# A change to a kernel

A Trainium2 kernel in raw Bass. Each change is traced through the code before it is run; then its result is given, and at the end why.

## The inputs

From the reference program:

~~~python
D_MODEL = 2048
BATCH = 1
SEQ = 256
DEPTH = 1
DIFF_HEADS = 8
DIFF_D = 64
NSA_HEADS = 8
NSA_KV = 2
NSA_GROUP = NSA_HEADS // NSA_KV
NSA_DK = 128
NSA_DV = 128
CMP_LEN = 32
CMP_STRIDE = 16
CMP_HIDDEN = 256
SLC_LEN = 64
SLC_TOPK = 16
WINDOW = 512
N_BUCKETS = 32
MAX_DISTANCE = 128
D_FF = 5632
CONV_W = 3
Q_BLOCK = 128
EPS = 1e-6
NEG = -1e30
FORCE = 1e30
TINY = 1e-30
DIFF_QK = DIFF_HEADS * 2 * DIFF_D
DIFF_V = DIFF_HEADS * 2 * DIFF_D
NSA_Q = NSA_HEADS * NSA_DK
NSA_K = NSA_KV * NSA_DK
NSA_V = NSA_KV * NSA_DV
N_GATES = NSA_HEADS * 3
SPLIT_SIZES = (DIFF_QK, DIFF_QK, DIFF_V, NSA_Q, NSA_K, NSA_V, NSA_K, NSA_V, NSA_K, NSA_V, N_GATES)
IN_COLS = 2 * DIFF_QK + DIFF_V + NSA_Q + 3 * (NSA_K + NSA_V) + N_GATES
MIX_WIDTH = DIFF_HEADS * 2 * DIFF_D + NSA_HEADS * NSA_DV
N_MIXERS = 2
N_A_LAYERS = (DEPTH + N_MIXERS - 1) // N_MIXERS
N_B_LAYERS = DEPTH // N_MIXERS
HGRN_EXPAND = 128
HGRN_HEADS = D_MODEL // HGRN_EXPAND
HGRN_KEY_DIM = HGRN_HEADS * HGRN_EXPAND
def setup_inputs(seed=0):
    out = dict(first_inputs(seed))
    for name, value in second_inputs(seed + 1).items():
        if name != "x":
            out[name + "_2"] = value
    return out
def setup_inputs(seed=0):
    import zlib
    import numpy as np
    out = dict(_drawn_inputs(seed))
    spreads = {}
    factors = {'lambda_q2': 51.384,
     'cmp_pos_k': 8.0,
     'conv_b': 5.499,
     'hgrn_gnorm_2': 16.437,
     'norm_pre_mix_2': 3.585,
     'norm_post_mix_2': 4.931,
     'norm_pre_ffn_2': 4.331,
     'norm_post_ffn_2': 23.139}
    for name, (base, spread) in spreads.items():
        noise = np.random.default_rng([zlib.crc32(name.encode()), seed]).standard_normal(out[name].shape)
        drawn = base * np.exp(spread * noise) if base else spread * noise
        out[name] = __import__('jax').numpy.asarray(drawn.astype(out[name].dtype))
    for name, factor in factors.items():
        out[name] = (out[name] * factor).astype(out[name].dtype)
    return out
~~~

## The kernel

This version passes the check below. Parts that the changes do not touch are left out, as marked.

~~~python
import math
from contextlib import ExitStack
import concourse.bass as bass
from concourse import mybir
ALU = mybir.AluOpType
ACT = mybir.ActivationFunctionType
F32 = mybir.dt.float32
F32R = mybir.dt.float32r
U8 = mybir.dt.uint8
AX = mybir.AxisListType
P = 128
S = 256
NT = S // P
D = 2048
KT = D // P
GC = 512
CK = 2
RING = 4
CPG = KT // CK
F = 5632
FT = F // P
DCH = FT // CK
NG = D // GC
FG = F // GC
# ... lines 25 to 39 left out
TOEP = 3 * P - 1
N_BUCKETS = 32
HPG = GC // P
HJ = D // GC
HGRP = 5
RC = ((0, 0), (1, 0), (0, 1), (1, 1))
# ... lines 46 to 58 stand in the diff
        self.n, self.i, self.sg, self.j, self.m, self.last = n, i, sg, j, m, last
        self.summed = sg in S_SGS
def down_steps():
    steps = []
    for i in range(NPAIR):
        for p, sg in enumerate(DOWN_ORDER):
            m0 = 4 * (i * FG + p)
            for j in range(7 if sg in S_SGS else 4):
                q = S_RAW[j] if sg in S_SGS else j
                steps.append(Step(len(steps), i, sg, j, None if q is None else m0 + q, p == FG - 1))
    return steps
# ... lines 70 to 75 stand in the diff
FREED = {d.m: d.n for d in DOWN}
PAIR_END = [max(d.n for d in DOWN if d.i == i) + 1 for i in range(NPAIR)]
SUM_END = [max(d.n for d in DOWN if d.i == i and d.summed) + 1 for i in range(NPAIR)]
SUMS = {}
for d in DOWN:
    if d.summed and d.j == 0:
        SUMS[d.i, d.sg] = 4 * len(SUMS)
N_SUMS = 4 * len(SUMS)
SECOND = {d.m + 1: SUMS[d.i, d.sg] for d in DOWN if d.summed and d.j == 0}
SUM_AT = {d.n: d for d in DOWN if d.summed and d.j == 0}
T_KC, T_VC, T_DQ, T_DK, T_NQ, T_KS, T_KW = 0, 2, 4, 12, 20, 28, 30
def bass_two_blocks(nc, T):
    with ExitStack() as ctx:
        def sb(name, shape, dt=F32, where=ctx):
            return where.enter_context(nc.sbuf_tensor(name, shape, dt))
        made = {}
        def sem(name):
            if name not in made:
                made[name] = ctx.enter_context(nc.semaphore(name))
            return made[name]
# ... lines 96 to 102 stand in the diff
        rstd = sb("rstd", [P, 4, NT])
        prs = sb("prs", [P, 4, NT])
        prime = sb("prime", [P, 1])
        uprow = sb("uprow", [P, S])
        upones = sb("upones", [P, P])
        psq = sb("psq", [P, 4, NT, NG])
        edge = sb("edge", [P, 1])
        sb("pad256", [P, 64])
        with ExitStack() as r:
# ... lines 112 to 118 stand in the diff
            cvu = sb("cvu", [P, 4, S], where=r)
        with ExitStack() as r:
            sqj = sb("sqj", [P, D], where=r)
        with ExitStack() as r:
# ... lines 123 to 194 left out
            gnc = sb("gnc", [P, 1], where=r)
        sb("hold2", [P, NT * D + 2 * FT * S + 512])
        with ExitStack() as r:
# ... lines 198 to 208 stand in the diff
        n = g = m = 0
        for name, chunks, groups in (("in1", IN1 * CPG + 2 * CMP_CH, IN1), ("out1", NG * CPG, NG),
                                     ("up1", 2 * FG * CPG, 2 * FG), ("down1", N_DOWN, NG),
                                     ("in2", HJ * HGRP * CPG, HJ * HGRP), ("out2", NG * CPG, NG),
                                     ("up2", 2 * FG * CPG, 2 * FG), ("down2", N_DOWN, NG)):
            cb[name], gb[name], rb[name] = n, g, m
# ... lines 215 to 221 stand in the diff
                sp.wait_ge(lo_done, n - RING + 1)
            sp.dma_start(dst, src).then_inc(landed[s], 16)
        def split_hi(act, n, s, turn):
            act.wait_ge(landed[s], turn)
            if not (isinstance(n, int) and n < RING):
                act.wait_ge(chunk_used, n - RING + 1)
            act.activation(whi[:, s, :], raw[:, s, :], ACT.Copy).then_inc(hi_done, 1)
        def split_lo(dve, n, s):
            dve.wait_ge(hi_done, n + 1)
            dve.tensor_tensor(wlo[:, s, :], raw[:, s, :], whi[:, s, :].bitcast(F32),
                              ALU.subtract).then_inc(lo_done, 1)
        def products(pe, n, s, out, xhi, xlo, k0, nk, ready=None):
            pe.wait_ge(lo_done, n + 1)
            for k in range(CK):
                kt = k0 + k
                if ready:
                    pe.wait_ge(sem("pre_lo"), lo_ready(ready, kt))
# ... lines 239 to 244 left out
            mm.then_inc(chunk_used, 1)
        def part_banks(half, j):
            return acc[j] if half == 0 else tp[j][:, :, :].rearrange("p (n k) t -> p n (k t)", n=NT)
        def products_turned(pe, n, s, half, k0, ready=None, row=None):
            pe.wait_ge(lo_done, n + 1)
            for k in range(CK):
                kt = k0 + k
                if ready:
                    pe.wait_ge(sem("pre_lo"), lo_ready(ready, kt))
                for ct in range(4):
                    c, o = slice(k * GC + ct * P, k * GC + (ct + 1) * P), part_banks(half, ct // 2)
                    if row and k == 0 and ct == 3:
                        pe.wait_ge(row, NT + 2)
# ... lines 258 to 261 left out
            mm.then_inc(chunk_used, 1)
        def group(pe, g):
            if not (isinstance(g, int) and g < 2):
                pe.wait_ge(group_free, g - 1)
        def s_hi(act, ph, i, per, c):
            n = cb[ph] + c + i * per
            split_hi(act, n, c % RING, 16 * (rb[ph] // RING + c // RING + 1) + i * (16 * (per // RING)))
        def s_lo(dve, ph, i, per, c):
            split_lo(dve, cb[ph] + c + i * per, c % RING)
        def s_load(sp, ph, i, per, c, src, kk=CK):
            load(sp, cb[ph] + c + i * per, c % RING, src, kk)
        def w_tile(w, k0, col):
            return w[k0 * P:(k0 + CK) * P, bass.ds(col, GC)].rearrange("(k p) c -> p k c", p=P)
# ... lines 275 to 282 left out
        TAIL_HI, TAIL_LO = 7, 8
# ... lines 284 to 351 left out
        def sumsq_dve(dve, ph, k):
            dve.wait_ge(sem("pre_sq"), NT * (k + 1))
            dve.tensor_scalar(rstd[:, k, :], rstd[:, k, :], 1.0 / D, EPS, ALU.mult, ALU.add)\
# ... lines 355 to 373 stand in the diff
                for j in range(RING):
                    if t == 0:
                        pe.wait_ge(lo_done, n + j + 1)
                    s = (n + j) % RING
                    for kk in range(CK):
# ... lines 379 to 383 left out
                    if t:
                        mm.then_inc(chunk_used, 1)
                if t == 0:
                    mm.then_inc(sem("token0"), 1)
        def last_act(act, ph, k, t, end):
# ... lines 389 to 391 left out
            else:
                act.wait_ge(chunk_used, end)
            if ph in ub and t == 0:
                act.wait_ge(sem("pre_sums"), 4 * NPAIR * (DOWNS.index(ph) + 1))
                other = P7B
            elif ph in ub:
                act.wait_ge(group_free, gb[ph] + NG - 1)
# ... lines 399 to 401 left out
            act.wait_ge(sem("rest"), REST[ph] + (2 * t + 2 if ph in ub else 2))
            act.activation(prs[:, k, t:t + 1], psq[:, k, t, NG - 1:NG], ACT.Sqrt, scale=1.0 / D,
                           bias=prs[:, k, t:t + 1]).then_inc(sem("post_root"), 1)
        def rest_dve(dve, ph, k):
            dve.wait_ge(group_free, gb[ph] + NG - 1)
            dve.tensor_reduce(prs[:, k, :], psq[:, k, :, 0:NG - 1], AX.X, ALU.add).then_inc(sem("rest"), 1)
# ... lines 408 to 414 stand in the diff
            m = dve.tensor_tensor(ybuf[:, t, c], acc[(gb[ph] + NG - 1) % 2][:, t, :], gain, ALU.mult)
            m.then_inc(group_free if t else sem(f"{ph}_y"), 1)
        def unroot_dve(dve, ph, k, t):
# ... lines 418 to 420 left out
        def last_dve(dve, ph, k, gain_row, nxt):
# ... lines 422 to 425 left out
            s_lo(dve, nxt, 0, 0, 0)
            add(1, 0)
            s_lo(dve, nxt, 0, 0, 1)
            unroot_dve(dve, ph, k, 1)
# ... lines 430 to 436 stand in the diff
        P1B, P5B = tp[0][:, 0:2, :].rearrange("p a t -> p (a t)"), tp[0][:, 2:4, :].rearrange("p a t -> p (a t)")
        P6B, P7B = tp[1][:, 0:2, :].rearrange("p a t -> p (a t)"), tp[1][:, 2:4, :].rearrange("p a t -> p (a t)")
        def cols(ph, c):
            return acc[(gb[ph] + c) % 2]
# ... lines 441 to 446 left out
        def regular(pe, ph, d):
# ... lines 448 to 457 left out
            mm.then_inc(chunk_used, 1)
        def one_of_seven(pe, ph, d):
# ... lines 460 to 468 left out
            mm.then_inc(chunk_used, 1)
        def down_last(pe, ph, i, n, sg, nxt):
            pe.wait_ge(sem("pre_sums"), 4 * (NPAIR * DOWNS.index(ph) + i) + 4)
            for t, c in blocks_of(i, nxt):
                for r in range(2):
                    s = (n + 2 * c + r) % RING
                    if t == 0:
                        pe.wait_ge(lo_done, cb[ph] + n + 2 * c + r + 1)
                    for kk in range(CK):
# ... lines 478 to 481 left out
                        mm = pe.matmul(cols(ph, c)[:, t, :], xl, whi[:, s, w], start=False,
                                       stop=(r == 1 and kk == CK - 1), skip_group_check=True)
                    if t:
                        mm.then_inc(chunk_used, 1)
# ... lines 486 to 492 stand in the diff
                    group(pe, gb[ph] + 2 * d.i + RC[d.j][1])
                if d.summed and d.n == DOWN_FIRST_SUM:
                    pe.wait_ge(group_free, gb[ph])
                if d.summed and d.i == 0 and d.j == 0:
                    pe.wait_ge(sem("seven_parts"), len(S_SGS) * DOWNS.index(ph) + S_SGS.index(d.sg) + 1)
                if d.sg == DOWN_ORDER[-2] and d.j == 2:
                    pe.wait_ge(sem("pre_sums"), 4 * (NPAIR * DOWNS.index(ph) + d.i) + 2)
                if d.last:
                    if d.j == 0:
                        down_last(pe, ph, d.i, d.n, d.sg, nxt)
                else:
# ... lines 504 to 510 stand in the diff
                dve.tensor_tensor(ybuf[:, t, gg * GC:(gg + 1) * GC], a[:, t, :], gain_row[:, gg * GC:(gg + 1) * GC],
                                  ALU.mult).then_inc(sem(f"{ph}_y"), 1)
        def back_group_act(act, ph, k, i, gg):
            act.wait_ge(sem(f"{ph}_y"), i * 4 + (2 * gg + 2))
            a = cols(ph, gg)
            for t in range(NT):
# ... lines 517 to 530 stand in the diff
            dve.wait_ge(hi_done, cb[ph] + d.n + 1)
            dve.tensor_tensor(wlo[:, d.n % RING, :], source7(d), whi[:, d.n % RING, :].bitcast(F32),
# ... lines 533 to 548 stand in the diff
            if which == 4:
                dve.wait_ge(sem("sums"), s0 + 3)
                dve.tensor_tensor(b21, b21, b22, ALU.add).then_inc(sem("sums"), 1)
        def c1_act(act, ph, k, t, nxt):
            act.wait_ge(sem("pre_sums"), 4 * NPAIR * (DOWNS.index(ph) + 1))
            if t:
                act.wait_ge(chunk_used, cb[ph] + PAIR_END[NPAIR - 1] - 2)
            else:
                act.wait_ge(sem("down_c1"), DOWNS.index(ph) + 1)
            act.activation(P5B if t else P6B, cols(ph, 0)[:, t, :], ACT.Square, accum_out=psq[:, k, t, NG - 2:NG - 1])\
               .then_inc(sem("down_c1sq"), 1)
        def back_act(act, ph, k, nxt):
            for d in DOWN[TAIL_HI:]:
# ... lines 562 to 565 left out
                if d.n == SUM_END[d.i] - 3:
                    act.wait_ge(lo_done, cb[ph] + SUM_END[d.i] - 3)
                    act.activation(Q7, P1B, ACT.Copy).then_inc(sem("down_p1"), 1)
# ... lines 569 to 584 left out
        def sums_c2(dve, ph, i):
            at = NPAIR * DOWNS.index(ph) + i + 1
            dve.wait_ge(sem("down_p1"), at)
            dve.wait_ge(chunk_used, cb[ph] + SUM_END[i] - 1)
            dve.tensor_tensor(U7, P6B, Q7, ALU.subtract).then_inc(sem("combined"), 1)
            dve.wait_ge(sem("combined"), 4 * at - 3)
            dve.tensor_tensor(W7, U7, P5B, ALU.subtract).then_inc(sem("combined"), 1)
            dve.wait_ge(sem("combined"), 4 * at - 2)
            dve.tensor_tensor(cols(ph, 1)[:, 0, :], cols(ph, 1)[:, 0, :], W7, ALU.add).then_inc(sem("pre_sums"), 1)
            dve.tensor_tensor(V7, W7, P7B, ALU.subtract).then_inc(sem("combined"), 1)
            dve.wait_ge(sem("combined"), 4 * at - 1)
            dve.tensor_tensor(cols(ph, 1)[:, 1, :], cols(ph, 1)[:, 1, :], V7, ALU.add).then_inc(sem("pre_sums"), 1)
        def sums_c1(dve, ph, i):
            at = NPAIR * DOWNS.index(ph) + i + 1
            dve.wait_ge(chunk_used, cb[ph] + SUM_END[i] + 2)
            dve.tensor_tensor(cols(ph, 0)[:, 0, :], cols(ph, 0)[:, 0, :], Q7, ALU.add).then_inc(sem("pre_sums"), 1)
            dve.tensor_tensor(M7, P7B, U7, ALU.subtract).then_inc(sem("combined"), 1)
            dve.wait_ge(sem("combined"), 4 * at - 0)
            dve.tensor_tensor(cols(ph, 0)[:, 1, :], cols(ph, 0)[:, 1, :], M7, ALU.add).then_inc(sem("pre_sums"), 1)
        def down_rest(dve, ph, k, t):
            dve.wait_ge(sem("down_c1sq"), NT * DOWNS.index(ph) + t + 1)
            dve.tensor_reduce(prs[:, k, t:t + 1], psq[:, k, t, 0:NG - 1], AX.X, ALU.add).then_inc(sem("rest"), 1)
            dve.wait_ge(sem("rest"), REST[ph] + 2 * t + 1)
            dve.tensor_scalar(prs[:, k, t:t + 1], prs[:, k, t:t + 1], 1.0 / D, EPS, ALU.mult, ALU.add)\
# ... lines 609 to 619 stand in the diff
                    if d.n == n:
                        seven_dve(dve, ph, sg, step)
                if d.n + 1 in SUM_AT:
                    weight_sum(dve, ph, SUM_AT[d.n + 1], 1)
                for back, which in ((0, 3), (1, 2), (2, 4)):
                    if d.n - back in SUM_AT:
# ... lines 626 to 648 left out
            else:
# ... lines 650 to 660 left out
                unroot_dve(dve, ph, k, 1)
                for q in range(NG):
                    add(q, 1)
# ... lines 664 to 669 stand in the diff
                    dve.wait_ge(sem(f"{ph}_y"), NT * (NG - 1) + 1)
                elif q == NG - 1 and t == 1:
                    dve.wait_ge(group_free, gb[ph] + NG)
                dve.scalar_tensor_tensor(out=x[:, t, c], in0=ybuf[:, t, c], scalar=prs[:, k, t:t + 1],
# ... lines 674 to 676 left out
        def x_ready(ph):
            def wait(e, q, t=None):
                e.wait_ge(sem(f"{ph}_x"), 2 * q + 2 if t is None else 2 * t + q + 1)
            return wait
        BODY = 2 * CPG
        def up_load(sp, ph, w):
            def body(i):
                for c in range(BODY):
                    s_load(sp, ph, i, BODY, c, w_tile(w, CK * (c % CPG), i * GC + c // CPG * F))
            with sp.Fori(0, FG) as i:
                body(i)
        def up_pe(pe, ph, src_ready):
            def body(i, first):
                for c in range(BODY):
                    if c % CPG == 0 and not first:
                        group(pe, gb[ph] + c // CPG + i * 2)
                    if first:
                        lead_pe(pe, ph, c, x, src_ready)
                    if first and c == 0:
                        pe.wait_ge(group_free, gb[ph])
                    products_turned(pe, cb[ph] + c + i * BODY, c % RING, c // CPG, CK * (c % CPG),
                                    ph if first and c < CPG else None, sem(f"{ph}_row") if first and c == CPG else None)
                    if first and c == CPG - 1:
                        pe.wait_ge(sem(f"{ph}_row"), NT)
                        pe.wait_ge(sem("ones"), 2)
                        pe.matmul(tp[1][:, 2, :], upones[:, :], cvu[:, 0, :], start=True, stop=True)\
                          .then_inc(sem(f"{ph}_row"), 1)
# ... lines 704 to 706 left out
        def up_act(act, ph, b, x_sem, x_count):
            cv = (cvg, cvu)
            def low_part(i, half):
                act.wait_ge(chunk_used, cb[ph] + CPG * (half + 1) + i * BODY)
# ... lines 711 to 715 left out
            def centre(i, half):
                act.wait_ge(sem(f"{ph}_ut"), i * 2 + (half + 1))
                act.wait_ge(sem(f"{ph}_hid"), i + 1)
# ... lines 719 to 723 left out
            def nonlinear(i):
                act.wait_ge(sem(f"{ph}_conv0"), i * 8 + 8)
                act.activation(cvg[:, :, :], cvg[:, :, :], ACT.Silu if b else ACT.Gelu_apprx_tanh)\
                   .then_inc(sem(f"{ph}_nl"), 1)
            def body(i, first):
                for c in range(LEAD if first else 0, BODY):
                    if first:
                        lead_act(act, ph, c, 2 * b + 1)
                    s_hi(act, ph, i, BODY, c)
                    if c == 1 and not first:
                        nonlinear(i - 1)
                    if c == 3 and not first:
                        low_part(i - 1, 1)
                    if c == 7 and first:
                        sumsq_act(act, ph, 2 * b + 1, x_sem, x_count)
                    if c == 6 and not first:
                        centre(i - 1, 1)
                    if c == CPG + 3:
# ... lines 742 to 757 stand in the diff
            def evacuate(i, half):
                dve.wait_ge(sem(f"{ph}_low"), i * 4 + (2 * half + 2))
# ... lines 760 to 762 left out
                m.then_inc(group_free, 1)
            def scaled(i, half):
                dve.wait_ge(group_free, gb[ph] + half + 1 + i * 2)
                dve.tensor_tensor(ut[half][:, :, :], ut[half][:, :, :], bcast(uprow[:, :], 1, 4), ALU.mult)\
                   .then_inc(sem(f"{ph}_ut"), 1)
# ... lines 768 to 784 left out
            def body(i, first):
                for c in range(LEAD if first else 0, BODY):
                    if first:
                        lead_dve(dve, ph, c, 2 * b + 1, source)
                    s_lo(dve, ph, i, BODY, c)
                    if c == 7 and first:
                        sumsq_dve(dve, ph, 2 * b + 1)
                        dve.memset(edge[:, :], 0.0).then_inc(sem(f"{ph}_conv1"), 8)
                        row_scale()
                    if c == 4 and not first:
                        evacuate(i - 1, 1)
                    if c == 5 and not first:
                        scaled(i - 1, 1)
                    if c == 7 and not first:
                        convolve(i - 1, 1)
                    if c == CPG + 1 and first:
                        dve.wait_ge(sem(f"{ph}_row"), NT + 1)
                        dve.tensor_copy(uprow[:, :], tp[1][:, 2, :]).then_inc(sem(f"{ph}_row"), 1)
                    if c == CPG + 4:
                        if first:
                            dve.wait_ge(sem(f"{ph}_row"), NT + 2)
                        evacuate(i, 0)
                    if c == CPG + 5:
# ... lines 808 to 848 stand in the diff
            a21_a21 = bass.AP(tensor=f.tensor, offset=f.offset + P, ap=[part, [0, 2], [S, 2], [1, P]])
            a11_a12 = bass.AP(tensor=f.tensor, offset=f.offset, ap=[part, [2 * S, 2], [S, 2], [1, P]])
            return h, sums, a11_a22, a21_a21, a11_a12
        def seven_act(act, ph, i, step):
            j = S_SGS.index(i) + len(S_SGS) * DOWNS.index(ph)
            to = parts[S_SGS.index(i)]
# ... lines 855 to 890 stand in the diff
            return bass.AP(tensor=ap.tensor, offset=ap.offset, ap=a[:at] + [[0, n]] + a[at:])
        def strided(ap, dims):
            return bass.AP(tensor=ap.tensor, offset=ap.offset, ap=[list(ap.ap[0])] + [list(d) for d in dims])
        par_in, mix_in = sem("par_in"), sem("mix_in")
        def x_load(sp, quarters):
            for q in quarters:
                c = slice(q * GC, (q + 1) * GC)
                sp.dma_start(x[:, :, c], T["x"][0][:, c].rearrange("(n p) c -> p n c", p=P)).then_inc(sem(f"x_in{q}"), 16)
# ... lines 899 to 904 left out
        def mix_row_load(act):
            act.dma_start(pst[0:KT, 0, :], T["pre_mix_norm"].rearrange("a (r c) -> (a r) c", c=P)).then_inc(sem("mix_row"), 16)
        def x_half_load(sp):
            c = slice(0, 2 * P)
            sp.dma_start(x[:, :, c], T["x"][0][:, c].rearrange("(n p) c -> p n c", p=P)).then_inc(sem("x_half"), 16)
        def first_load(sp):
            w = w_tile(T["w_in"][0], 0, ORD1[0] * GC)
            sp.dma_start(raw[:, 0, 0:GC], w[:, 0, :]).then_inc(sem("half_in"), 16)
            c = slice(2 * P, GC)
            sp.dma_start(x[:, :, c], T["x"][0][:, c].rearrange("(n p) c -> p n c", p=P)).then_inc(sem("x_in0"), 16)
            sp.dma_start(raw[:, 0, GC:2 * GC], w[:, 1, :]).then_inc(landed[0], 16)
        def later_sp(sp):
            for j in range(3):
                sp.dma_start(pst[0:2 * FT, 1 + j, :], T["conv_w"][0, j].rearrange("(r c) -> r c", c=P)).then_inc(par_in, 16)
                sp.dma_start(pst[0:2 * FT, 5 + j, :], T["ffn_w_conv_2"][0, j].rearrange("(r c) -> r c", c=P)).then_inc(par_in, 16)
            sp.dma_start(pst[0:2 * FT, 4, :], T["conv_b"][0].rearrange("(r c) -> r c", c=P)).then_inc(par_in, 16)
            sp.dma_start(tabaug[0:N_BUCKETS, :], T["rel_bias"]).then_inc(par_in, 16)
            sp.dma_start(onehot[:, :], T["onehot"]).then_inc(par_in, 16)
        N_PAR = 9 * 16
        def setup_pool(pool):
# ... lines 925 to 932 left out
            pool.dma_start(wg[:, :, :], T["w_in"][0][:, G0:G0 + NGATE].rearrange("(k p) c -> p k c", p=P)).then_inc(mix_in, 16)
            for a, name in enumerate(("cmp_k_w2", "cmp_v_w2")):
                pool.dma_start(w2[:, a, :, :], T[name][0].rearrange("(k p) c -> p k c", p=P)).then_inc(mix_in, 16)
            pool.dma_start(cmask[:, :, :, :], T["cmask"]).then_inc(mix_in, 16)
            pool.dma_start(sub[:, :], bcast(T["diff_subln"][0], 0, P)).then_inc(mix_in, 16)
            for j, name in enumerate(("lambda_q1", "lambda_k1", "lambda_q2", "lambda_k2")):
                pool.dma_start(lam4[:, j, :], bcast(T[name][0], 0, P)).then_inc(mix_in, 16)
# ... lines 940 to 1053 left out
                s_load(sp, "out1", 0, 0, n, w_tile(T["w_out"][0], CK * PR1[q], g * GC))
        def x0_ready(pe, q):
            pe.wait_ge(sem(f"x_in{q}"), 16)
        def m1_pe(pe):
# ... lines 1058 to 1120 left out
            def hidden(n, c):
# ... lines 1122 to 1442 left out
        def m1_dve(dve):
# ... lines 1444 to 1518 left out
            def soft(u):
# ... lines 1520 to 1534 left out
                dve.scalar_tensor_tensor(out=scb[u % 2][:, :, 0:nk], in0=sc, scalar=(64 if diff else P) ** -0.5,
                                         in1=bcast(b, 1, 2), op0=ALU.mult, op1=ALU.add).then_inc(sem("m1_sb"), 1)
# ... lines 1537 to 1565 left out
            def normed(r):
# ... lines 1567 to 1572 left out
                dve.tensor_tensor(o, o, bcast(drs[:, :, hs], 3, P), ALU.mult).then_inc(sem("d_n"), 1)
                dve.wait_ge(sem("d_n"), r + 1)
                dve.tensor_tensor(o, o, bcast(bcast(sub[:, :], 1, nh), 1, NT), ALU.mult).then_inc(sem("m1_diff"), 1)
            def mix_lo(q):
                dve.wait_ge(sem("pre_hi"), lo_ready1(q))
                for k in range(2):
                    kt = 2 * PR1[q] + k
# ... lines 1580 to 1586 stand in the diff
                    dve.tensor_tensor(ybuf[:, t, g * GC:(g + 1) * GC], a[:, t, :], gbo1[:, g * GC:(g + 1) * GC],
                                      ALU.mult).then_inc(sem("out1_y"), 1)
            def softmaxes(m):
# ... lines 1590 to 1622 left out
            for half in range(2):
                c = slice(half * GC, (half + 1) * GC)
                dve.wait_ge(hi_done if half else sem("half_hi"), 1)
                dve.tensor_tensor(wlo[:, 0, c], raw[:, 0, c], whi[:, 0, c].bitcast(F32), ALU.subtract)\
                   .then_inc(lo_done if half else sem("half_lo"), 1)
# ... lines 1628 to 1659 left out
        Q_, FF, FB, V_, G_ = range(5)
# ... lines 1661 to 1792 left out
                s_load(sp, "out2", 0, 0, n, w_tile(T["hgrn_w_out_2"][0], CK * c, g * GC))
# ... lines 1794 to 1815 left out
        def m2_act(act):
            def evacuate(gi):
# ... lines 1818 to 1825 left out
                for t in range(NT):
                    dst = gs[:, t, :] if k == G_ else vt[:, t, :] if k == V_ else stg[:, k, t, :]
# ... lines 1828 to 1923 left out
        def m2_dve(dve):
            def op(i, k):
                up, se = sem("m2_up"), sem("m2_se")
# ... lines 1927 to 2048 left out
            for n in range(len(LAID2)):
# ... lines 2050 to 2054 left out
                s_lo(dve, "out2", 0, 0, n)
                between(N2 + n)
                for g in range(3):
                    if n == DONE2[g, 7] + 3:
                        out2_group_dve(dve, g)
                if n == len(LAID2) - 2:
# ... lines 2061 to 2067 stand in the diff
                dve.tensor_tensor(ybuf[:, t, g * GC:(g + 1) * GC], a[:, t, :], gbo2[:, g * GC:(g + 1) * GC],
# ... lines 2069 to 2075 stand in the diff
            x_half_load(sp)
            m1_load(sp)
            up_load(sp, "up1", T["w_up"][0])
            back_load(sp, "down1", T["w_down"][0])
# ... lines 2080 to 2083 left out
            sp.wait_ge(sem("down2_x"), NG)
            sp.dma_start(T["out"][0][0:P, :], x[:, 0, :]).then_inc(sem("out"), 16)
            for q in range(NG):
                c = slice(q * GC, (q + 1) * GC)
                sp.wait_ge(sem("down2_x"), NG + q + 1)
                sp.dma_start(T["out"][0][P:S, c], x[:, 1, c]).then_inc(sem("out"), 16)
            sp.wait_ge(sem("out"), 16 * (NG + 1))
        @block.gpsimd
        def _(pool):
# ... lines 2093 to 2105 stand in the diff
            setup_pe(pe)
            m1_pe(pe)
            up_pe(pe, "up1", x_ready("out1"))
            back_pe(pe, "down1", 1, sem("up1_hid"), "in2")
            m2_pe(pe)
            up_pe(pe, "up2", x_ready("out2"))
            back_pe(pe, "down2", 3, sem("up2_hid"), None)
        @block.scalar
        def _(act):
# ... lines 2115 to 2117 left out
            up_act(act, "up1", 0, sem("out1_x"), 8)
            back_act(act, "down1", 1, "in2")
            m2_act(act)
            up_act(act, "up2", 1, sem("out2_x"), 8)
# ... lines 2122 to 2136 left out
def _constants():
# ... lines 2138 to 2143 left out
    row = np.where(delta < 0, N_BUCKETS, bucket)
# ... lines 2145 to 2154 left out
def kernel(**inputs):
# ... lines 2156 to 2160 left out
    for name in _INS:
        a = _np.ascontiguousarray(inputs[name])
        arrays[f"in_{name}_dram"] = a
        args[name] = nc.dram_tensor(f"in_{name}_dram", a.shape, mybir.dt.from_np(a.dtype), kind="ExternalInput").ap()
    for name, a in _constants().items():
        arrays[f"const_{name}_dram"] = a
        args[name] = nc.dram_tensor(f"const_{name}_dram", a.shape, mybir.dt.from_np(a.dtype), kind="ExternalInput").ap()
    args["scratch"] = nc.dram_tensor("scratch_dram", (16, P, TOEP), F32).ap()
    args["out"] = nc.dram_tensor("out_0_dram", (1, S, D), F32, kind="ExternalOutput").ap()
# ... lines 2170 to 2172 left out
~~~

## The check

Each version is built for the chip and then run in the instruction-level simulator with its race detector on. The run must end, and the outputs must be finite and agree with the reference within bounds. A version can fail by a data race, a semaphore race, a deadlock, NaN or inf, wrong values, a read of memory that it has not written, or a refusal by the build. The simulator fills memory that was never written with NaN and refuses most reads of bytes that still belong to an earlier tile.

## Change 1, to the kernel above

~~~diff
--- before.py
+++ after.py
@@ -46,13 +46,15 @@
 SC = ((0, 0), (0, 1), (1, 1), (1, 0))
 S_RAW = (0, 2, 3, None, None, 2, 3)
 S_A = (0, 6, 1, 4, 3, 5, 2)
-S_SGS = (9, 10)
+S_SGS = (2, 5, 9, 10)
+SPLIT_IN_UP = (2, 5)
 R_SGS = tuple(sg for sg in range(FG) if sg not in S_SGS)
-DOWN_ORDER = (0, 1, 2, 3, 4, 5, 9, 6, 10, 7, 8)
+DOWN_ORDER = (0, 1, 2, 3, 5, 4, 9, 6, 10, 7, 8)
 NPAIR = D // (2 * GC)
 DOWNS = ("down1", "down2")
-SEVEN_ACT = {(9, 9): 0, (11, 9): 1, (12, 10): 0, (14, 10): 1}
-SEVEN_DVE = {(8, 9): 0, (10, 9): 1, (11, 9): 2, (12, 10): 0, (13, 10): 1, (14, 10): 2}
+GAINS = {("out1", None): 16, ("down1", 0): 32, ("down1", 1): 48, ("out2", None): 64, ("down2", 0): 80, ("down2", 1): 96}
+SEVEN_ACT = {(10, 9): 0, (16, 9): 1, (27, 10): 0, (29, 10): 1}
+SEVEN_DVE = {(15, 9): 1, (17, 9): 2, (26, 10): 0, (28, 10): 1, (30, 10): 2}
 REST = {"out1": 0, "down1": 2, "out2": 6, "down2": 8}
 class Step:
     def __init__(self, n, i, sg, j, m, last):
@@ -70,6 +72,12 @@
 DOWN = down_steps()
 N_DOWN = len(DOWN)
 M_DOWN = 4 * FG * NPAIR
+SLOTS = 2 * RING
+SLOT = [m % SLOTS if m < M_DOWN - SLOTS else m % RING for m in range(M_DOWN)]
+TURN = [SLOT[:m].count(SLOT[m]) for m in range(M_DOWN)]
+BEFORE = [max([k for k in range(m) if SLOT[k] == SLOT[m]], default=None) for m in range(M_DOWN)]
+MAIN_TURNS, MORE_TURNS = SLOT.count(0), SLOT.count(RING)
+LAST_MORE = max(d.n for d in DOWN if d.m is not None and SLOT[d.m] >= RING)
 DOWN_FIRST_SUM = next(d.n for d in DOWN if d.summed)
 assert DOWN_ORDER[0] in R_SGS and DOWN_ORDER[1] in R_SGS and DOWN_ORDER[-1] in R_SGS and DOWN_ORDER[-2] in R_SGS
 assert DOWN_ORDER[-3] in S_SGS
@@ -96,7 +104,9 @@
         raw = sb("raw", [P, RING, CK * GC])
         whi = sb("whi", [P, RING, CK * GC], F32R)
         wlo = sb("wlo", [P, RING, CK * GC], F32R)
-        x = sb("x", [P, NT, D])
+        with ExitStack() as r:
+            x = sb("x", [P, NT, D], where=r)
+        more = sb("more", [P, RING, CK * GC])
         ident = sb("ident", [P, P])
         gains = sb("gains", [P, 4, KT])
         taps = sb("taps", [P, 2, 4, 2 * FT])
@@ -112,7 +122,15 @@
             ybuf = sb("ybuf", [P, NT, D], where=r)
             hhi = sb("hhi", [P, 4 * len(R_SGS), S], F32R, r)
             hlo = sb("hlo", [P, 4 * len(R_SGS), S], F32R, r)
-            hraw = [sb(f"hraw{j}", [P, 4, S], where=r) for j in range(len(S_SGS))]
+            parts = [sb(f"parts{j}", [P, 2, 14, P], F32R, r) for j in range(len(SPLIT_IN_UP))]
+            h9 = sb("h9", [P, 4, S], where=r)
+        hidden, psums = {9: h9}, {}
+        for j, sg in enumerate(SPLIT_IN_UP):
+            with ExitStack() as r:
+                sb(f"hold_h{sg}", [P, NT * D + 8 * len(R_SGS) * S + j * 28 * P + 6 * P], where=r)
+                hidden[sg] = sb(f"h{sg}", [P, 4, S], where=r)
+                sb(f"hold_s{sg}", [P, 6 * P], where=r)
+                psums[sg] = sb(f"psums{sg}", [P, 8, P], where=r)
         with ExitStack() as r:
             ut = [sb(f"ut{j}", [P, 4, S], where=r) for j in range(2)]
             cvg = sb("cvg", [P, 4, S], where=r)
@@ -198,11 +216,18 @@
             ahl = sb("ahl", [P, 2, KT, S], F32R, r)
             ahi, alo = ahl[:, 0, :, :], ahl[:, 1, :, :]
         with ExitStack() as r:
-            parts = [sb(f"parts{j}", [P, 2, 14, P], F32R, r) for j in range(len(S_SGS))]
+            parts += [sb(f"parts{j}", [P, 2, 14, P], F32R, r) for j in range(len(SPLIT_IN_UP), len(S_SGS))]
             gbd = sb("gbd", [P, 2 * GC], where=r)
+        with ExitStack() as r:
+            sb("hold_s9", [P, 20 * P], where=r)
+            psums[9] = sb("psums9", [P, 8, P], where=r)
+            sb("hold_h10", [P, 6 * P], where=r)
+            hidden[10] = sb("h10", [P, 4, S], where=r)
+            sb("hold_s10", [P, 6 * P], where=r)
+            psums[10] = sb("psums10", [P, 8, P], where=r)
         acc = [ctx.enter_context(nc.psum_tensor(f"acc{i}", [P, NT, GC], F32)) for i in range(2)]
         tp = [ctx.enter_context(nc.psum_tensor(f"tp{i}", [P, 4, S], F32)) for i in range(2)]
-        landed = [sem(f"landed{i}") for i in range(RING)]
+        landed = [sem(f"landed{i}") for i in range(SLOTS)]
         hi_done, lo_done, chunk_used = sem("hi_done"), sem("lo_done"), sem("chunk_used")
         group_free = sem("group_free")
         cb, gb, rb, ub = {}, {}, {}, {"down1": 0, "down2": N_SUMS}
@@ -215,7 +240,7 @@
             assert n % RING == 0 and m % RING == 0
             n += chunks
             g += groups
-            m += M_DOWN if name in ub else chunks
+            m += RING * MAIN_TURNS if name in ub else chunks
         def load(sp, n, s, src, kk=CK):
             dst = raw[:, s, :].rearrange("p (k c) -> p k c", k=kk)
             if not (isinstance(n, int) and n < RING):
@@ -355,19 +380,37 @@
                .then_inc(sem("pre_ms"), 1)
             dve.wait_ge(sem("pre_root"), k + 1)
             dve.reciprocal(rstd[:, k, :], rstd[:, k, :]).then_inc(sem("pre_rstd"), 1)
+        def down_slot(m):
+            return raw[:, SLOT[m], :] if SLOT[m] < RING else more[:, SLOT[m] - RING, :]
+        def down_landed(e, ph, m):
+            turns = rb[ph] // RING if SLOT[m] < RING else MORE_TURNS * DOWNS.index(ph)
+            e.wait_ge(landed[SLOT[m]], 16 * (turns + TURN[m] + 1))
         def back_load(sp, ph, w):
             for m in range(M_DOWN):
                 i, p, q = m // (4 * FG), m // 4 % FG, m % 4
                 sg = DOWN_ORDER[p]
                 r, c = (SC if sg in S_SGS else RC)[q]
+                if m == M_DOWN - RING:
+                    x_back(sp, ph)
                 if m < RING:
                     sp.wait_ge(lo_done, cb[ph] - RING + m + 1)
-                elif m - RING in SECOND:
-                    sp.wait_ge(sem("sums"), ub[ph] + SECOND[m - RING] + 2)
+                elif m < SLOTS:
+                    sp.wait_ge(sem("x_out"), 16 * (DOWNS.index(ph) + 1))
+                elif BEFORE[m] in SECOND:
+                    sp.wait_ge(sem("sums"), ub[ph] + SECOND[BEFORE[m]] + 2)
                 else:
-                    sp.wait_ge(lo_done, cb[ph] + FREED[m - RING] + 1)
-                sp.dma_start(raw[:, m % RING, :].rearrange("p (k c) -> p k c", k=CK),
-                             w_tile(w, CK * (2 * sg + r), i * (2 * GC) + c * GC)).then_inc(landed[m % RING], 16)
+                    sp.wait_ge(lo_done, cb[ph] + FREED[BEFORE[m]] + 1)
+                sp.dma_start(down_slot(m).rearrange("p (k c) -> p k c", k=CK),
+                             w_tile(w, CK * (2 * sg + r), i * (2 * GC) + c * GC)).then_inc(landed[SLOT[m]], 16)
+        def x_home():
+            return T["scratch"].rearrange("a p c -> (a p c)")[0:P * NT * D].rearrange("(p n c) -> p n c", p=P, n=NT)
+        def x_away(pool, b, out_x):
+            pool.wait_ge(out_x, 2 * NG)
+            pool.dma_start(x_home(), x[:, :, :]).then_inc(sem("x_out"), 16)
+        def x_back(sp, ph):
+            sp.wait_ge(lo_done, cb[ph] + LAST_MORE + 1)
+            for t in range(NT):
+                sp.dma_start(x[:, t, :], x_home()[:, t, :]).then_inc(sem("x_back"), 16)
         def last_products(pe, ph, k, n, xhi, xlo, kts):
             out = acc[(gb[ph] + NG - 1) % 2]
             for t in range(NT):
@@ -408,7 +451,7 @@
             dve.wait_ge(sem("rest"), REST[ph] + 1)
             dve.tensor_scalar(prs[:, k, :], prs[:, k, :], 1.0 / D, EPS, ALU.mult, ALU.add).then_inc(sem("rest"), 1)
         def last_y(dve, ph, k, t, gain_row):
-            dve.wait_ge(sem(f"{ph}_gain"), 16 * NPAIR if ph in ub else 16)
+            dve.wait_ge(sem("gain"), GAINS[ph, NPAIR - 1 if ph in ub else None])
             dve.wait_ge(sem("last_sq"), NT * k + t + 1)
             c = slice((NG - 1) * GC, NG * GC)
             gain = gain_row[:, GC:2 * GC] if ph in ub else gain_row[:, c]
@@ -430,7 +473,7 @@
             add(0, 1)
             last_y(dve, ph, k, 1, gain_row)
             add(1, 1)
-        SUM1, SUM3 = ybuf[:, 0, 2 * GC:4 * GC], ybuf[:, 1, 2 * GC:4 * GC]
+        SUM1 = ybuf[:, 0, 2 * GC:4 * GC]
         Q7, U7 = ybuf[:, 0, 2 * GC:3 * GC], ybuf[:, 0, 3 * GC:4 * GC]
         W7, V7 = ybuf[:, 1, 2 * GC:3 * GC], ybuf[:, 1, 3 * GC:4 * GC]
         M7 = W7
@@ -486,7 +529,7 @@
                 if i == NPAIR - 1 and t == 0:
                     mm.then_inc(sem("token0") if c else sem("down_c1"), 1)
         def back_pe(pe, ph, k, ready, nxt):
-            pe.wait_ge(ready, len(R_SGS) + 1)
+            pe.wait_ge(ready, max(R_SGS) + 2)
             pe.wait_ge(group_free, gb[ph] - 1)
             for d in DOWN:
                 if d.i and d.sg == DOWN_ORDER[0] and d.j in (0, 2):
@@ -504,7 +547,7 @@
                     pe.wait_ge(lo_done, cb[ph] + d.n + 1)
                     (one_of_seven if d.summed else regular)(pe, ph, d)
         def back_group_dve(dve, ph, gg, gain_row):
-            dve.wait_ge(sem(f"{ph}_gain"), 16)
+            dve.wait_ge(sem("gain"), GAINS[ph, 0])
             dve.wait_ge(chunk_used, cb[ph] + PAIR_END[0] - (0 if gg else 2))
             a = cols(ph, gg)
             for t in range(NT):
@@ -517,14 +560,16 @@
                 m = act.activation(a[:, t, :], a[:, t, :], ACT.Square,
                                    accum_out=psq[:, k, t, bass.ds(i * 2 + gg, 1)])
             m.then_inc(group_free, 1)
+        def sum3(d):
+            return ybuf[:, d.i, 2 * GC * d.i:2 * GC * (d.i + 1)]
         def source7(d):
-            return SUM1 if d.summed and d.j == 3 else SUM3 if d.summed and d.j == 4 else raw[:, d.m % RING, :]
+            return SUM1 if d.summed and d.j == 3 else sum3(d) if d.summed and d.j == 4 else down_slot(d.m)
         def down_hi(act, ph, d):
             n = cb[ph] + d.n
             if d.summed and d.j >= 3:
                 act.wait_ge(sem("sums"), ub[ph] + SUMS[d.i, d.sg] + d.j - 2)
             else:
-                act.wait_ge(landed[d.m % RING], 16 * ((rb[ph] + d.m) // RING + 1))
+                down_landed(act, ph, d.m)
             act.wait_ge(chunk_used, n - RING + 1)
             act.activation(whi[:, d.n % RING, :], source7(d), ACT.Copy).then_inc(hi_done, 1)
         def down_lo(dve, ph, d):
@@ -533,16 +578,14 @@
                               ALU.subtract).then_inc(lo_done, 1)
         def weight_sum(dve, ph, d, which):
             s0 = ub[ph] + SUMS[d.i, d.sg]
-            b11, b12, b22, b21 = (raw[:, (d.m + q) % RING, :] for q in range(4))
-            def there(q):
-                dve.wait_ge(landed[(d.m + q) % RING], 16 * ((rb[ph] + d.m + q) // RING + 1))
+            b11, b12, b22, b21 = (down_slot(d.m + q) for q in range(4))
             if which == 1:
-                there(0)
-                there(1)
+                down_landed(dve, ph, d.m)
+                down_landed(dve, ph, d.m + 1)
                 dve.tensor_tensor(SUM1, b11, b12, ALU.add).then_inc(sem("sums"), 1)
             if which == 3:
-                there(2)
-                dve.tensor_tensor(SUM3, b12, b22, ALU.add).then_inc(sem("sums"), 1)
+                down_landed(dve, ph, d.m + 2)
+                dve.tensor_tensor(sum3(d), b12, b22, ALU.add).then_inc(sem("sums"), 1)
             if which == 2:
                 dve.wait_ge(sem("sums"), s0 + 1)
                 dve.tensor_tensor(b22, b22, SUM1, ALU.add).then_inc(sem("sums"), 1)
@@ -609,11 +652,15 @@
                .then_inc(sem("rest"), 1)
         def c1_y(dve, ph, t, gain_row):
             c = slice((NG - 2) * GC, (NG - 1) * GC)
-            dve.wait_ge(sem(f"{ph}_gain"), 16 * NPAIR)
+            dve.wait_ge(sem("gain"), GAINS[ph, NPAIR - 1])
             dve.wait_ge(sem("down_c1sq"), NT * DOWNS.index(ph) + t + 1)
             m = dve.tensor_tensor(ybuf[:, t, c], cols(ph, 0)[:, t, :], gain_row[:, 0:GC], ALU.mult)
             m.then_inc(group_free if t else sem(f"{ph}_y"), 1)
         def back_dve(dve, ph, k, gain_row, nxt):
+            last_hidden(dve, ph)
+            seven_dve(dve, ph, 9, 0)
+            if TAIL_LO in SUM_AT:
+                weight_sum(dve, ph, SUM_AT[TAIL_LO], 1)
             for d in DOWN[TAIL_LO:]:
                 down_lo(dve, ph, d)
                 for (n, sg), step in SEVEN_DVE.items():
@@ -664,6 +711,8 @@
         def add_rows(dve, ph, k):
             def add(q, t):
                 c = slice(q * GC, (q + 1) * GC)
+                if ph in ub:
+                    dve.wait_ge(sem("x_back"), 16 * NT * (DOWNS.index(ph) + 1))
                 if ph in ub and q >= NG - 2:
                     dve.wait_ge(group_free if t else sem(f"{ph}_y"), gb[ph] + NG if t else 6)
                 elif q == NG - 1 and t == 0:
@@ -742,16 +791,19 @@
                         low_part(i, 0)
                     if c == CPG + 6:
                         centre(i, 0)
-            body(0, True)
-            with act.Fori(1, FG) as i:
-                body(i, False)
+                    if i - 1 in SPLIT_IN_UP and c == 11:
+                        seven_act(act, DOWNS[b], i - 1, 0)
+                    if i - 2 in SPLIT_IN_UP and c == 2:
+                        seven_act(act, DOWNS[b], i - 2, 1)
+            for i in range(FG):
+                body(i, i == 0)
             for c in range(TAIL_HI):
-                s_hi(act, f"down{b + 1}", 0, 0, c)
+                down_hi(act, DOWNS[b], DOWN[c])
                 if c == 1:
                     nonlinear(FG - 1)
                 if c == 3:
                     low_part(FG - 1, 1)
-                if c == 6:
+                if c == 4:
                     centre(FG - 1, 1)
         def up_dve(dve, ph, b, source):
             cv = (cvg, cvu)
@@ -808,41 +860,53 @@
                         scaled(i, 0)
                     if c == CPG + 7:
                         convolve(i, 0)
-            body(0, True)
-            with dve.Fori(1, FG) as i:
-                body(i, False)
+                    if i - 1 in SPLIT_IN_UP and c == 10:
+                        seven_dve(dve, DOWNS[b], i - 1, 0)
+                    if i - 2 in SPLIT_IN_UP and c == 0:
+                        seven_dve(dve, DOWNS[b], i - 2, 1)
+                    if i - 2 in SPLIT_IN_UP and c == 3:
+                        seven_dve(dve, DOWNS[b], i - 2, 2)
+            for i in range(FG):
+                body(i, i == 0)
             for c in range(TAIL_LO):
-                s_lo(dve, f"down{b + 1}", 0, 0, c)
-                if c == 4:
+                down_lo(dve, DOWNS[b], DOWN[c])
+                if c == 3:
                     evacuate(FG - 1, 1)
+                    scaled(FG - 1, 1)
                 if c == 5:
-                    scaled(FG - 1, 1)
-                if c == 7:
                     convolve(FG - 1, 1)
-        def up_pool(pool, ph):
+        def up_pool(pool, ph, b, out_x):
             pool.memset(prime[:, :], 0.0).then_inc(sem(f"{ph}_hid"), 1)
-            for i in range(FG):
+            x_away(pool, b, out_x)
+            for i in range(FG - 1):
                 pool.wait_ge(sem(f"{ph}_nl"), i + 1)
                 pool.wait_ge(sem(f"{ph}_conv1"), i * 8 + 16)
                 if i in S_SGS:
-                    pool.tensor_tensor(hraw[S_SGS.index(i)][:, :, :], cvg[:, :, :], cvu[:, :, :], ALU.mult)\
+                    pool.tensor_tensor(hidden[i][:, :, :], cvg[:, :, :], cvu[:, :, :], ALU.mult)\
                         .then_inc(sem(f"{ph}_hid"), 1)
                     continue
+                r = len(R_SGS) * b + R_SGS.index(i)
                 k = 4 * R_SGS.index(i)
-                pool.tensor_tensor(cvg[:, :, :], cvg[:, :, :], cvu[:, :, :], ALU.mult).then_inc(sem(f"{ph}_pr"), 1)
-                pool.wait_ge(sem(f"{ph}_pr"), R_SGS.index(i) + 1)
-                pool.tensor_copy(hhi[:, k:k + 4, :], cvg[:, :, :]).then_inc(sem(f"{ph}_hh"), 1)
-                pool.wait_ge(sem(f"{ph}_hh"), R_SGS.index(i) + 1)
+                pool.tensor_tensor(cvg[:, :, :], cvg[:, :, :], cvu[:, :, :], ALU.mult).then_inc(sem("hid_step"), 1)
+                pool.wait_ge(sem("hid_step"), 2 * r + 1)
+                pool.tensor_copy(hhi[:, k:k + 4, :], cvg[:, :, :]).then_inc(sem("hid_step"), 1)
+                pool.wait_ge(sem("hid_step"), 2 * r + 2)
                 pool.tensor_tensor(hlo[:, k:k + 4, :], cvg[:, :, :], hhi[:, k:k + 4, :].bitcast(F32), ALU.subtract)\
                     .then_inc(sem(f"{ph}_hid"), 1)
+        def last_hidden(dve, ph):
+            up = f"up{ph[-1]}"
+            dve.wait_ge(chunk_used, cb[ph])
+            dve.wait_ge(sem(f"{up}_nl"), FG)
+            dve.wait_ge(sem(f"{up}_conv1"), 8 * FG + 8)
+            dve.tensor_tensor(hidden[FG - 1][:, :, :], cvg[:, :, :], cvu[:, :, :], ALU.mult)\
+               .then_inc(sem(f"{up}_hid"), 1)
         def down_pool(pool, ph, name):
             pool.wait_ge(chunk_used, cb[ph])
             gain_load(pool, ph, gbd, name, 0)
             pool.wait_ge(sem(f"{ph}_y"), 2 * NT)
             gain_load(pool, ph, gbd, name, 1)
         def seven_views(i):
-            h = hraw[S_SGS.index(i)]
-            sums = ybuf[:, 0, 0:2 * GC].rearrange("p (b c) -> p b c", c=P)
+            h, sums = hidden[i], psums[i]
             f = h[:, 0, 0:1]
             part = list(f.ap[0])
             a11_a22 = bass.AP(tensor=f.tensor, offset=f.offset, ap=[part, [2 * S + P, 2], [S, 2], [1, P]])
@@ -855,36 +919,38 @@
             h, sums, a11_a22, a21_a21, a11_a12 = seven_views(i)
             if step == 0:
                 act.wait_ge(sem(f"up{ph[-1]}_hid"), i + 2)
-                act.wait_ge(chunk_used, cb[ph])
+                if i not in SPLIT_IN_UP:
+                    act.wait_ge(chunk_used, cb[ph])
                 act.activation(to[:, 0, 0:4, :].rearrange("p (b k) c -> p b k c", b=2), a11_a12, ACT.Copy)\
                     .then_inc(sem("seven_hi"), 1)
                 act.activation(to[:, 0, 4:6, :], h[:, 2:4, P:S], ACT.Copy).then_inc(sem("seven_hi"), 1)
             else:
-                act.wait_ge(sem("seven_sum"), 3 * j + 3)
-                act.activation(to[:, 0, 6:14, :], sums, ACT.Copy).then_inc(sem("seven_hi"), 1)
+                act.wait_ge(sem("seven_sum"), 4 * j + 4)
+                act.activation(to[:, 0, 6:14, :], sums[:, :, :], ACT.Copy).then_inc(sem("seven_hi"), 1)
         def seven_dve(dve, ph, i, step):
             j = S_SGS.index(i) + len(S_SGS) * DOWNS.index(ph)
             to = parts[S_SGS.index(i)]
             h, sums, a11_a22, a21_a21, a11_a12 = seven_views(i)
             if step == 0:
                 dve.wait_ge(sem(f"up{ph[-1]}_hid"), i + 2)
-                if j:
-                    dve.wait_ge(sem("seven_parts"), j)
+                if i not in SPLIT_IN_UP:
+                    dve.wait_ge(chunk_used, cb[ph])
                 dve.tensor_tensor(sums[:, 0:4, :].rearrange("p (b k) c -> p b k c", b=2), a11_a22, a21_a21, ALU.subtract)\
                     .then_inc(sem("seven_sum"), 1)
-                dve.wait_ge(sem("seven_sum"), 3 * j + 1)
+                dve.wait_ge(sem("seven_sum"), 4 * j + 1)
                 dve.tensor_tensor(sums[:, 4:6, :], h[:, 0:2, 0:P], sums[:, 2:4, :], ALU.add).then_inc(sem("seven_sum"), 1)
-                dve.wait_ge(sem("seven_sum"), 3 * j + 2)
+                dve.wait_ge(sem("seven_sum"), 4 * j + 2)
                 dve.tensor_tensor(sums[:, 6:8, :], h[:, 2:4, 0:P], sums[:, 4:6, :], ALU.subtract)\
                     .then_inc(sem("seven_sum"), 1)
             if step == 1:
                 dve.wait_ge(sem("seven_hi"), 3 * j + 2)
                 dve.tensor_tensor(to[:, 1, 0:4, :].rearrange("p (b k) c -> p b k c", b=2), a11_a12,
                                   to[:, 0, 0:4, :].bitcast(F32).rearrange("p (b k) c -> p b k c", b=2), ALU.subtract)
-                dve.tensor_tensor(to[:, 1, 4:6, :], h[:, 2:4, P:S], to[:, 0, 4:6, :].bitcast(F32), ALU.subtract)
+                dve.tensor_tensor(to[:, 1, 4:6, :], h[:, 2:4, P:S], to[:, 0, 4:6, :].bitcast(F32), ALU.subtract)\
+                   .then_inc(sem("seven_sum"), 1)
             if step == 2:
                 dve.wait_ge(sem("seven_hi"), 3 * j + 3)
-                dve.tensor_tensor(to[:, 1, 6:14, :], sums, to[:, 0, 6:14, :].bitcast(F32), ALU.subtract)\
+                dve.tensor_tensor(to[:, 1, 6:14, :], sums[:, :, :], to[:, 0, 6:14, :].bitcast(F32), ALU.subtract)\
                     .then_inc(sem("seven_parts"), 1)
         def bcast(ap, at, n):
             a = [list(d) for d in ap.ap]
@@ -1580,7 +1646,7 @@
                     dve.tensor_tensor(alo[:, kt, :], B_CMP[:, k * S:(k + 1) * S], ahi[:, kt, :].bitcast(F32), ALU.subtract)\
                        .then_inc(sem("pre_lo"), 1)
             def out1_group(g):
-                dve.wait_ge(sem("out1_gain"), 16)
+                dve.wait_ge(sem("gain"), GAINS["out1", None])
                 dve.wait_ge(chunk_used, DONE_O[g])
                 a = acc[(gb["out1"] + g) % 2]
                 for t in range(NT):
@@ -2061,7 +2127,7 @@
                     rest_dve(dve, "out2", 2)
             last_dve(dve, "out2", 2, gbo2, "up2")
         def out2_group_dve(dve, g):
-            dve.wait_ge(sem("out2_gain"), 16)
+            dve.wait_ge(sem("gain"), GAINS["out2", None])
             dve.wait_ge(chunk_used, cb["out2"] + DONE2[g, 7])
             a = acc[(gb["out2"] + g) % 2]
             for t in range(NT):
@@ -2069,7 +2135,7 @@
                                   ALU.mult).then_inc(sem("out2_y"), 1)
         def gain_load(pool, ph, dst, name, half=None):
             row = T[name][0] if half is None else T[name][0][half * 2 * GC:(half + 1) * 2 * GC]
-            pool.dma_start(dst[:, :], bcast(row, 0, P)).then_inc(sem(f"{ph}_gain"), 16)
+            pool.dma_start(dst[:, :], bcast(row, 0, P)).then_inc(sem("gain"), 16)
         block = ctx.enter_context(nc.Block())
         @block.sync
         def _(sp):
@@ -2093,13 +2159,13 @@
             setup_pool(pool)
             pool.wait_ge(sem("m1_o"), UNITS)
             gain_load(pool, "out1", gbo1, "post_mix_norm")
-            up_pool(pool, "up1")
+            up_pool(pool, "up1", 0, sem("out1_x"))
             down_pool(pool, "down1", "post_ffn_norm")
             pool.wait_ge(chunk_used, cb["in2"])
             pool.dma_start(gnc[:, :], T["hgrn_gnorm_2"][0].rearrange("(p o) -> p o", o=1)).then_inc(sem("m2_gn"), 16)
             pool.dma_start(lmask[:, :, :], T["lmask"]).then_inc(sem("m2_gn"), 16)
             gain_load(pool, "out2", gbo2, "norm_post_mix_2")
-            up_pool(pool, "up2")
+            up_pool(pool, "up2", 1, sem("out2_x"))
             down_pool(pool, "down2", "norm_post_ffn_2")
         @block.tensor
         def _(pe):
~~~

### Trace

1. The hunks in order.
- S_SGS becomes (2,5,9,10), with SPLIT_IN_UP, a new DOWN_ORDER, GAINS and new SEVEN tables.
- SLOT, TURN and BEFORE give eight weight slots.
- x gets its own stack, so `more` takes x's bytes.
- h2, h5 and psums2/5 are laid over parts0/1, psums9/10 and h10 over parts2/3, and h9 lies after parts1.
- `landed` grows to eight and rb steps by RING * MAIN_TURNS.
- back_load uses both slot sets; x_away and x_back carry x through `scratch`.
- The gain semaphores merge into one.
- SUM3 becomes sum3(d); back_pe's wait is reworded.
- back_dve gains last_hidden, seven step 0 and a first sum.
- add waits x_back.
- The up loops of ACT and DVE unroll, and their tails move.
- up_pool stops at FG-1 and uses hid_step.
- seven_sum goes from 3 to 4 per j.

2. Counts. One pair has 4*7 + 7*4 = 56 steps, so N_DOWN = 112, divisible by 4. M_DOWN = 88. Pair 0 runs sg0 at 0..3, sg1 at 4..7, sg2 at 8..14, sg3 at 15..18, sg5 at 19..25, sg4 at 26..29, sg9 at 30..36, sg6 at 37..40, sg10 at 41..47, sg7 at 48..51, sg8 at 52..55. The three asserts hold: 0, 1, 8 and 7 are regular, 10 is summed.

3. Slots. m = 0..79 take m % 8 and 80..87 take m % 4. Slot 0 has ten turns plus m = 80 and 84, so MAIN_TURNS = 12; slot 4 has MORE_TURNS = 10. After down1, rb has grown by 48, twelve turns on each raw slot, which is what the next `s_hi` computes. First trips: m = 4 waits x_out; m = 8 has BEFORE 0 and waits for step 0's lo. Middle: m = 16 reuses m = 8, the raw q0 of sg2, freed by lo of step 8. m = 17 reuses m = 9, which is in SECOND and waits s0+2; its readers, sums 1 and 3, are exactly those two increments. Last: m = 84 has BEFORE 80. in2 slot c follows m = 84+c, used by the last four steps. The counts agree.

4. Can `more` destroy x while it is needed? x is 2*2048 floats and `more` 4*1024, the same 16 KiB. x_away waits `out_x, 2 * NG` = 8, every add of the out phase. Loads m = 4..7 wait x_out, but that says nothing of other readers of x in up. Those are lead_pe and sumsq_act in the first body. SP has by then passed m = 3, waiting `lo_done` at cb[ph]; the last up lo needs the last hi, which follows ACT's sumsq and needs chunk_used far beyond body 0. All readers are behind it.

5. The way back. Last slots 4..7 belong to m = 76..79, pair 1's p = 8, sg10. LAST_MORE is sg10's j = 6. Its sums read and write b12, b22, b21 earlier on DVE than that lo. `sp.wait_ge(lo_done, cb[ph] + LAST_MORE + 1)` therefore follows every access of `more`. SP reaches it before m = 84, which needs a later step (m = 80 of sg7), so no cycle. add waits 32*(index+1), the full sum of both DMAs, so sharing one semaphore is harmless. Scratch holds 16*128*383 = 784384 elements against 524288 needed; the mixer's use of it lies in left-out lines, before the out1 adds by data flow.

6. Overlays, in floats from ybuf. ybuf 0..4096, hhi to 11264, hlo to 18432, parts0 to 22016, parts1 to 25600, h9 to 26624; hold2 covers 27136. h2 sits at 4096+14336+768 = 19200, which is parts0 `[0, 6:14]` exactly; psums2 is at 20992, parts0 `[1, 6:14]`. h5 at 22784 and psums5 at 24576 match parts1. Past hold2, psums9 at 2560, h10 at 4352 and psums10 at 6144 match parts2 and parts3; gbd still ends at 8192, the size of ahl.

7. Does overwriting h2 come too early? ACT step 1 writes `to[:, 0, 6:14, :]` over h after `seven_sum, 4 * j + 4`. DVE step 0 makes three increments and step 1 the fourth, on the second of its two reads of h. The first read carries none; the Trainium skill's TensorE page states VectorE's queue is strict FIFO, and its VectorE page that a next op not held may start earlier, which leaves the point to the first op's completion: both ops have equal-quadrant operands, and the first streams its reads ahead of the second's. The second's completion is therefore past the first's reads. Step 2 subtracts in place over sums, element on element, after ACT's third seven_hi. Closed.

8. Order of j: sg2 in bodies 3 and 4, sg5 in 6 and 7, sg9 from back_dve's start, step 1 at 15 and 2 at 17, sg10 at 26, 28, 30. ACT: 10, 16, 27, 29. So 4j and 3j line up. Could they lock? DVE body 3 c=10 waits hid 4, from Pool after nl 3 (ACT c=1) and conv1 32 (DVE c=7). DVE body 4 c=0 needs ACT body 3 c=11; ACT c=2 needs DVE c=0; DVE c=3 needs ACT c=2. All point backwards. PE needs parts 1..4 at steps 8, 19, 30, 41; all are made earlier.

9. The tail. ACT does low_part after hi 3; DVE evacuates and scales after lo 3, making ut 22; ACT centres after hi 4; DVE convolves after lo 5. hi 5 follows centre and does not need convolve. PE step 0 needs hid 10: memset plus i = 0..8. PE step 8 needs group_free gb, from evacuate.

10. last_hidden waits nl 11 and conv1 96, equal to the removed Pool wait at i = 10, and chunk_used cb before h10 overwrites ahl. Its hid increment makes 12; Pool's eleven precede it, since centre(10) waits 11. So no wait is met by a wrong increment.

11. SUM1 and sum3. ut0, ut1, cvg, cvu take ybuf's four quarters. The sum at n = 8 writes SUM1, old ut1, after last_hidden has seen conv1 complete. sum3 of pair 0 takes ut0, before that pair's y; of pair 1 it takes `ybuf[:, 1, 2048/2:]`, clear of pair 0's y in both tokens' first halves. Pair 1's first sum is now at step 64; U7, W7, V7 of pair 0 must be spent. PE's down_last waits pre_sums +4 in pair 0, so tp is read out before pair 1, and DVE's reads precede through that count, PE's chunk_used, ACT's hi_done and DVE's wait in down_lo. The call lines of sums_c1 are left out, but PE could not leave pair 0 without them.

12. Gains: 16, 32, 48, 64, 80, 96 in Pool's issue order, each load issued after the previous was waited upon (down's second waits y 4, whose maker waited 32). hid_step runs 2r+1, 2r+2 with r up to 13. Semaphores: +4 landed, -3 gains, -4 pr/hh, +1 hid_step, +2 x, net zero.

13. No fault was found. The riskiest access is `more` over x, closed by the x_out wait together with the m < RING lo_done waits, and by x_back's LAST_MORE wait. Left-out lines of regular, one_of_seven and mixer 2's aliases keep some doubt. The forecast is a pass; if it fails, an ordering fault in an overlaid buffer is likeliest.

Verdict before the run: it passes the check (chance of passing: 80 in 100).

### Result

The version failed with a semaphore race.

~~~text
SemaphoreRace: Pool (I-1463) increments semaphore 133:gain from 48 to 64 and is not ordered after DVE (I-18452)'s wait for it >= 48, which can be met by Pool (I-1459) (incremented it to 48) and also by this update: on hardware the wait may pass after either.
~~~

## Trying a fix

Pool (I-1459) is down1's load of pair 1's gains: it lifts `gain` from 32 to 48. Pool (I-1463) is out2's load, which lifts it to 64. The DVE wait for >= 48 stands in `c1_y` or `last_y` of down1. Between the two loads Pool waits only `chunk_used, cb["in2"]`, which PE can meet before DVE has waited and which says nothing of the first load's completion. Merging `down1_gain` and `out2_gain` into one semaphore set this off. The other pairs of loads are parted: 16 to 32 by up1 and 64 to 80 by up2, 32 to 48 and 80 to 96 by the y counts. A repair that keeps the one semaphore must order the increment to 64 after that wait or after the increments up to 48. Pool's own wait for 48 gives the second, for all four DVE waits at once.

~~~diff
--- before.py
+++ after.py
@@ -2165,4 +2165,5 @@
             pool.dma_start(gnc[:, :], T["hgrn_gnorm_2"][0].rearrange("(p o) -> p o", o=1)).then_inc(sem("m2_gn"), 16)
             pool.dma_start(lmask[:, :, :], T["lmask"]).then_inc(sem("m2_gn"), 16)
+            pool.wait_ge(sem("gain"), GAINS["down1", NPAIR - 1])
             gain_load(pool, "out2", gbo2, "norm_post_mix_2")
             up_pool(pool, "up2", 1, sem("out2_x"))
~~~

Out2's load is issued only once `gain` stands at 48, so its increment follows all those that the DVE waits count. The load that brings 48 is already issued by Pool and depends on nothing later, so no cycle arises, and no semaphore or memory is added. The new wait is itself followed by the increment to 64 on the same queue. What remains is a fault in mixer 2's left-out lines, up2 or down2 that this one hid. Chance of passing: 84 in 100.

The patched version passed the check.

The pass confirms that Pool's wait for 48 orders the increment to 64, and the check reports no other fault; the patched version was not run on a chip. It cures the fault with little added order: out2's gain load can no longer overlap down1's second one, and no part of the change is lost. The same wait could stand inside `gain_load`, for the previous count, which would cover every handover.

## Why change 1 failed

The rule is the simulator's: an increment that a wait does not count, but by which the wait can also be met, must come after that wait, or after the increments it counts. The Trainium skill's DMA page gives the chip side: two in-flight DMAs on one semaphore can fill a count by separate engine increments, so `gbd` could be read before it has landed, if that load stayed late (likely rare, not run). Separate `down1_gain` and `out2_gain` had prevented this.

The trace in hindsight. Step 12 went wrong: "each load issued after the previous was waited upon". It gave a ground only for down's second load and assumed the rest of the five handovers. At 16 to 32 and 64 to 80, `x_away`'s `pool.wait_ge(out_x, 2 * NG)` waits for every add of the out phase; at 32 to 48 and 80 to 96 stands `pool.wait_ge(sem(f"{ph}_y"), 2 * NT)`. At 48 to 64 the step had to ask two things: whether Pool waits behind DVE's waits, and, failing that, whether it waits for its own earlier load. The printed lines of the failing version held neither.

Step 7 also closed on an inference: that the second subtract's completion lies past the first's reads was reasoned, not stated by a page in those words. Neither run reported it. Step 13's "No fault was found" falls with step 12, and its choice of `more` over x as the riskiest access was not where the run failed. The patched version passed with the slots, overlays and semaphore totals as the trace counted them.

To carry over. When several DMA loads are merged onto one semaphore, check for each next load that its increment is ordered after the increments up to the previous count, or after every wait for that count. For the first, the issuing queue can wait for that count itself, or on something made after another engine's wait for it; a count of PE's finished chunks does not cover a wait that DVE comes to only after its splits for those chunks.
